# A change to a kernel

A Trainium2 kernel in Tile for eight cores. Each change is traced through the code before it is run; then its result is given, and at the end why.

## The inputs

From the reference program:

~~~python
D_MODEL = 2048
BATCH = 1
SEQ = 256
DEPTH = 1
CTX_LEN = 256
GRID_W = 64
HEAD_DIM = 64
N_Q_HEADS = D_MODEL // (2 * HEAD_DIM)
N_KV_HEADS = N_Q_HEADS // 4
ATTN_WIDTH = N_Q_HEADS * HEAD_DIM
KV_WIDTH = N_KV_HEADS * HEAD_DIM
POOL_WINDOWS = (2, 4, 8, 16)
POOL_GROUPS = len(POOL_WINDOWS)
POOL_WIDTH = D_MODEL - ATTN_WIDTH
POOL_GROUP_DIM = POOL_WIDTH // POOL_GROUPS
MIX_WIDTH = ATTN_WIDTH + POOL_WIDTH
IN_WIDTH = ATTN_WIDTH + 2 * KV_WIDTH + POOL_WIDTH
D_FF = 4 * D_MODEL
WINDOW = 128
BLOCK = 128
ROPE_BASE = 10000.0
N_MOD = 6
EPS = 1e-6
NEG_INF = -1e30
kernel_name = "hymba_style_window_gqa_pool_diffusion_block"
_drawn_inputs = setup_float32
def setup_float32(seed: int = 0) -> dict:
    key = jax.random.key(0)
    ks = jax.random.split(key, 18)
    f32 = jnp.float32
    nrm = lambda k, shape, s: jax.random.normal(k, shape, f32) * s
    return {
        "x": nrm(ks[0], (BATCH, SEQ, D_MODEL), 1.0),
        "c": nrm(ks[1], (BATCH, D_MODEL), 1.0),
        "ctx": nrm(ks[2], (BATCH, CTX_LEN, D_MODEL), 1.0),
        "c_ctx": nrm(ks[3], (D_MODEL,), 1.0),
        "norm_attn_w": 1.0 + nrm(ks[4], (DEPTH, D_MODEL), 0.02),
        "norm_mlp_w": 1.0 + nrm(ks[5], (DEPTH, D_MODEL), 0.02),
        "w_ada": nrm(ks[6], (DEPTH, D_MODEL, N_MOD * D_MODEL), 0.5 * D_MODEL ** -0.5),
        "b_ada": nrm(ks[7], (DEPTH, N_MOD * D_MODEL), 0.02),
        "w_in": nrm(ks[8], (DEPTH, D_MODEL, IN_WIDTH), D_MODEL ** -0.5),
        "attn_sink": nrm(ks[9], (DEPTH, N_Q_HEADS), 1.0),
        "pool_w": nrm(ks[10], (DEPTH, POOL_GROUPS, POOL_GROUP_DIM, POOL_GROUP_DIM), POOL_GROUP_DIM ** -0.5),
        "pool_scale": 1.0 + nrm(ks[11], (DEPTH, POOL_WIDTH), 0.1),
        "w_out": nrm(ks[12], (DEPTH, MIX_WIDTH, D_MODEL), MIX_WIDTH ** -0.5),
        "w_mlp_up": nrm(ks[13], (DEPTH, D_MODEL, D_FF), D_MODEL ** -0.5),
        "w_mlp_down": nrm(ks[14], (DEPTH, D_FF, D_MODEL), D_FF ** -0.5),
        "final_norm_w": 1.0 + nrm(ks[15], (D_MODEL,), 0.02),
    }
def setup_float32(seed=0):
    import zlib
    import numpy as np
    out = dict(_drawn_inputs(seed))
    spreads = {}
    factors = {'ctx': 3.62,
     'norm_attn_w': 8.0,
     'norm_mlp_w': 5.816,
     'attn_sink': 8.0,
     'pool_scale': 2.756,
     'final_norm_w': 2.762}
    for name, (base, spread) in spreads.items():
        noise = np.random.default_rng([zlib.crc32(name.encode()), seed]).standard_normal(out[name].shape)
        drawn = base * np.exp(spread * noise) if base else spread * noise
        out[name] = __import__('jax').numpy.asarray(drawn.astype(out[name].dtype))
    for name, factor in factors.items():
        out[name] = (out[name] * factor).astype(out[name].dtype)
    return out
def setup_inputs():
    return {k: jnp.asarray(v).astype(jnp.bfloat16) for k, v in setup_float32(0).items()}
~~~

## The kernel

This version passes the check below.

~~~python
import numpy as np
import ml_dtypes
import concourse.bass as bass
from concourse import mybir
BF = mybir.dt.bfloat16
H16 = mybir.dt.float16
F32 = mybir.dt.float32
ALU = mybir.AluOpType
ACTF = mybir.ActivationFunctionType
AX = mybir.AxisListType
ALL8 = ("core_a", "core_b", "hbm")
PAIR = ("core_a", "core_b")
EPS = 1e-6
def input_shard_spec():
    return {
        "x": (None, None, ALL8),
        "ctx": (None, None, ALL8),
        "norm_attn_w": (None, ALL8),
        "norm_mlp_w": (None, ALL8),
        "w_in": (None, ALL8, None),
        "attn_sink": (None, ALL8),
        "pool_w": (None, PAIR, None, None),
        "pool_scale": (None, PAIR),
        "w_out": (None, None, ALL8),
        "w_mlp_up": (None, None, ALL8),
        "w_mlp_down": (None, ALL8, None),
    }
def _tables():
    bf = ml_dtypes.bfloat16
    ident = np.eye(128, dtype=np.float32)
    rot = np.zeros((128, 128), np.float32)
    for m in range(128):
        d = m % 32
        if d < 16:
            rot[m + 16, m] = -1.0
        else:
            rot[m - 16, m] = 1.0
    q = np.arange(128)
    mask0 = np.where(q[None, :] > q[:, None], -1e30, 0.0).astype(np.float32)
    mask1 = np.where(q[None, :] < q[:, None], -1e30, 0.0).astype(np.float32)
    tb = np.concatenate([ident, mask0, mask1], axis=1).astype(bf)
    t = np.arange(256)
    inv = 10000.0 ** (-np.arange(0, 32, 2, dtype=np.float32) / np.float32(32))
    inv = inv.astype(np.float32)
    ang = np.zeros((128, 256), np.float32)
    for p in range(128):
        d = p % 64
        pos = (t // 64) if d < 32 else (t % 64)
        ang[p] = pos.astype(np.float32) * inv[d % 16]
    dup = np.zeros((128, 128), np.float32)
    for m in range(128):
        dup[m % 64, m] = 1.0
    t16 = np.concatenate([ident, rot, dup, np.cos(ang), np.sin(ang)], axis=1).astype(np.float16)
    pm = np.zeros((8, 128, 256), np.float32)
    for r in range(8):
        g, h = r // 2, r % 2
        w = (2, 4, 8, 16)[g]
        lo = np.clip(t - w // 2, 0, 256)
        hi = np.clip(t - w // 2 + w, 0, 256)
        s = np.arange(256)[:, None]
        P = ((s >= lo[None]) & (s < hi[None])) / (hi - lo)[None].astype(np.float64)
        P = P - np.eye(256)
        pm[r, :, 0:128] = P[h * 128 : h * 128 + 128, h * 128 : h * 128 + 128]
        halo = P[120:136, h * 128 : h * 128 + 128].copy()
        tok = np.arange(120, 136)
        halo[(tok // 128) == h] = 0
        pm[r, :, 128:256] = np.tile(halo, (8, 1))
    tl = np.zeros((128, 392), np.float32)
    for p in range(128):
        tl[p, 7 + (p % 16) * 8] = 1.0
        tl[p, 136 + (p % 16) * 8 + p // 16] = 1.0
    for j in range(8):
        tl[j, 264 + j : 392 : 8] = 1.0
    ms = np.zeros((128, 128), np.float32)
    for k in range(128):
        ms[k, (k // 8) * 8 : (k // 8) * 8 + 8] = 1.0
    return tb, t16, pm.astype(np.float16), tl.astype(bf), ms
def kernel(tc, ins, outs):
    nc = tc.nc
    tb_np, t16_np, pm_np, tl_np, ms_np = _tables()
    tb_d = nc.inline_tensor(tb_np, name="t_tb")
    t16_d = nc.inline_tensor(t16_np, name="t_t16")
    pm_d = nc.inline_tensor(pm_np, name="t_pm")
    tl_d = nc.inline_tensor(tl_np, name="t_tl")
    ms_d = nc.inline_tensor(ms_np, name="t_ms")
    sync, act, dve, pe = nc.sync, nc.scalar, nc.vector, nc.tensor
    wada = ins["w_ada"][0].rearrange("(p k) (g c) -> p k g c", p=128, g=6)
    SH_A, SC_A, G_A, SH_M, SC_M, G_M = range(6)
    SYNC = mybir.DependencyInfo(mybir.DependencyClass.Sync, mybir.DependencyReason.DATA)
    loads = []
    def ld(out, in_, gate=None, depth=3, track=True):
        i = sync.dma_start(out=out, in_=in_)
        if depth and len(loads) >= depth:
            tc.add_manual_dep(i.ins, loads[-depth].ins.name, SYNC, reason="pace")
        if gate is not None:
            tc.add_manual_dep(i.ins, gate.ins.name, SYNC, reason="gate")
        if track:
            loads.append(i)
        return i
    with tc.sbuf_pool(name="main", bufs=1) as mp, tc.psum_pool(name="ps", bufs=8) as pp, tc.manual_schedule():
        def ps(name, dt=F32):
            return pp.tile([128, 512 if dt == F32 else 1024], dt, tag="ps", name=name)
        tb = mp.tile([128, 384], BF, name="tb")
        t16 = mp.tile([128, 896], H16, name="t16")
        pm = mp.tile([128, 256], H16, name="pm")
        pw = mp.tile([128, 2, 256], BF, name="pw")
        cc_raw = mp.tile([128, 2, 16], BF, name="cc_raw")
        vrow = mp.tile([1, 2306], BF, name="vrow")
        ones = mp.tile([128, 128], BF, name="ones")
        ident = tb[:, 0:128]
        ident16, rotT, dup16 = t16[:, 0:128], t16[:, 128:256], t16[0:64, 256:384]
        cosT, sinT = t16[:, 384:640], t16[:, 640:896]
        wout = mp.tile([128, 16, 256], BF, name="wout")
        wup = [mp.tile([128, 16, 256], BF, name=f"wup{i}") for i in range(4)]
        aT = [mp.tile([128, 8, 128], BF, name=f"aT{h}") for h in range(2)]
        mT = mp.tile([128, 8, 2, 128], BF, name="mT")
        zall = [mp.tile([128, 8, 2, 128], BF, name="zall0"), mp.tile([128, 8, 2, 130], BF, name="zall1")]
        ssall = [mp.tile([8, 128], F32, name=f"ssall{h}") for h in range(2)]
        e0d = mp.tile([128, 8, 4], F32, name="e0d")
        x1r = mp.tile([128, 2, 256], BF, name="x1r")
        gmb = mp.tile([128, 8, 256], BF, name="gmb")
        r4 = [[mp.tile([128, 512], BF, name=f"r4_{h}_{n}") for n in range(4)] for h in range(2)]
        fin = [mp.tile([128, 8, 256], BF, name=f"fin{h}") for h in range(2)]
        xT = mp.tile([128, 2, 256], BF, name="xT")
        mod = mp.tile([128, 6, 2, 2], F32, name="mod")
        vcol = mp.tile([128, 8], F32, name="vcol")
        sC = mp.tile([128, 16, 2], BF, name="sC")
        early = tc.sbuf_pool(name="early", bufs=1)
        ep = early.__enter__()
        xc = ep.tile([128, 4, 256], BF, name="xc")
        win_kv = ep.tile([128, 2, 512], BF, name="win_kv")
        win_q = ep.tile([128, 2, 1024], BF, name="win_q")
        win_u = ep.tile([128, 2, 1024], BF, name="win_u")
        sk = ep.tile([64, 4, 2, 512], H16, name="sk")
        sq = ep.tile([128, 8, 256], H16, name="sq")
        sv = ep.tile([128, 4, 2, 4, 64], H16, name="sv")
        su = ep.tile([128, 4, 2, 256], H16, name="su")
        suh = ep.tile([16, 4, 2, 256], H16, name="suh")
        rk = ep.tile([64, 8, 512], H16, name="rk")
        rq = ep.tile([128, 8, 256], H16, name="rq")
        rv = ep.tile([128, 8, 256], H16, name="rv")
        ru = ep.tile([128, 8, 256], H16, name="ru")
        rb = ep.tile([128, 8, 5], F32, name="rb")
        ruh = ep.tile([128, 256], H16, name="ruh")
        ld(xc[:, 0:2, :], ins["x"][0].rearrange("(t p) f -> p t f", p=128), depth=0)
        pid = sync.partition_id()
        act.dma_start(out=xc[:, 2:4, :], in_=ins["ctx"][0].rearrange("(t p) f -> p t f", p=128))
        wt = mp.tile([128, 512], BF, name="wt")
        epst = mp.tile([128, 1], F32, name="epst")
        dve.memset(epst[:], EPS)
        dve.memset(wt[:], 0.0)
        dve.memset(ones[:], 1.0)
        onef = mp.tile([1, 1], F32, name="onef")
        dve.memset(onef[:], 1.0)
        dmy = mp.tile([128, 4], F32, name="dmy")
        act.activation(dmy[:, 3:4], epst[:], ACTF.Exp)
        act.dma_start(out=cc_raw[:, 0, :], in_=ins["c"][0].rearrange("(p k) -> p k", p=128))
        act.dma_start(out=cc_raw[:, 1, :], in_=ins["c_ctx"].rearrange("(p k) -> p k", p=128))
        act.dma_start(out=tb[:], in_=tb_d[:, :])
        winv = ins["w_in"][0].rearrange("(k p) c -> p k c", p=128)
        ada = {}
        def load_ada(kind, gate=None, depth=3, halves=(0, 1)):
            for hf in halves:
                t = mp.tile([128, 8, 256], BF, tag="ada", bufs=6, name=f"ada{kind}_{hf}")
                ld(t[:], wada[:, hf * 8 : hf * 8 + 8, kind, bass.ds(pid * 256, 256)], gate=gate, depth=depth)
                ada[kind, hf] = t
        def warm(n, name):
            pw_ = ps(f"warm_{name}")
            for _ in range(n):
                pe.matmul(pw_[:], lhsT=wt[:, 0:128], rhs=wt[:], start=True, stop=True)
        G = [list(range(8))]
        shared = [e0d, rk, rq, rv, ru, ruh, rb, mT, x1r, gmb] + aT + zall + ssall + r4[0] + r4[1] + fin
        coll = tc.collective(replica_groups=G, shared_outs=[t[:] for t in shared], sems=30)
        cl = coll.__enter__()
        semi = iter(cl.sems)
        def send(dst, src, pat, rep=True, **kw):
            s = next(semi)
            k = dict(repeat=pat) if rep else dict(rearrange=pat)
            inc = cl.remote_dma_broadcast_einops(dst, src, remote_sem=s, **k, **kw)
            cl.wait_inc(s, inc, acquire=[dst])
        ss = mp.tile([128, 4], F32, name="ss")
        junk = mp.tile([128, 256], BF, name="junk")
        junkd = mp.tile([128, 256], F32, name="junkd")
        ec = mp.tile([128, 32], F32, name="ec")
        for t in range(2):
            dve.scalar_tensor_tensor(junkd[:], xc[:, t, :], 1.0, xc[:, t, :], ALU.mult, ALU.mult, accum_out=ss[:, t : t + 1])
        for t in range(2, 4):
            ss_last = act.activation(junk[:], xc[:, t, :], ACTF.Square, accum_out=ss[:, t : t + 1])
        send(e0d[:], ss[:], "R p f -> S p R f")
        act.activation(ec[:], cc_raw[:].rearrange("p a k -> p (a k)"), ACTF.Exp, scale=-1.0)
        act.activation(dmy[:, 0:1], ec[:, 0:1], ACTF.Sqrt)
        ec1 = mp.tile([128, 32], F32, name="ec1")
        dve.tensor_scalar(ec1[:], ec[:], 1.0, None, ALU.add)
        dve.reciprocal(ec1[:], ec1[:])
        dve.tensor_tensor(
            sC[:].rearrange("p k a -> p a k"), cc_raw[:], ec1[:].rearrange("p (a k) -> p a k", a=2), ALU.mult
        )
        id16 = mp.tile([128, 128], H16, name="id16")
        dve.tensor_copy(id16[:], ident)
        load_ada(SC_A, depth=0)
        ld(vrow[0:1, 1536:1792], ins["norm_attn_w"][0:1, :], depth=0, gate=ss_last)
        ld(
            vrow[0:1, 0:1536].rearrange("o (g c) -> o g c", g=6),
            ins["b_ada"].rearrange("o (g c) -> o g c", g=6)[:, :, bass.ds(pid * 256, 256)],
            depth=0,
        )
        ld(win_kv[:], winv[:, :, 1024:1536], depth=0)
        ld(win_q[:], winv[:, :, 0:1024], depth=0)
        load_ada(SH_A, depth=0, halves=(0,))
        load_ada(SH_A, depth=0, halves=(1,))
        ld(vrow[0:1, 1792:2048], ins["norm_mlp_w"][0:1, :], depth=0)
        ld(vrow[0:1, 2048:2304], ins["pool_scale"][0:1, :], depth=0)
        ld(vrow[0:1, 2304:2306], ins["attn_sink"][0:1, :], depth=0)
        ld(win_u[:], winv[:, :, 1536:2560], depth=0)
        ld(t16[:], t16_d[:, :], depth=0)
        pv = ps("pv")
        def to_col(a, b):
            for i in range(a, min(b, 6)):
                pe.matmul(pv[:, i : i + 1], lhsT=vrow[0:1, 1536 + i * 128 : 1664 + i * 128], rhs=ones[0:1, 0:1], start=True, stop=True)
            if b == 8:
                pe.matmul(pv[:, 6:8], lhsT=ones[0:1, :], rhs=vrow[0:1, 2304:2306], start=True, stop=True)
            dve.tensor_copy(vcol[:, a : min(b, 6)], pv[:, a : min(b, 6)])
            if b == 8:
                dve.tensor_scalar(vcol[:, 6:8], pv[:, 6:8], -1.0, None, ALU.mult)
        pmods = {}
        def ada_mm(kind, hfs=(0, 1)):
            if 0 in hfs:
                pmods[kind] = [ps(f"pmod{kind}_{ft}") for ft in range(2)]
            for hf in hfs:
                for ft in range(2):
                    for k in range(8):
                        pe.matmul(pmods[kind][ft][:, 0:2], lhsT=ada[kind, hf][:, k, ft * 128 : ft * 128 + 128], rhs=sC[:, hf * 8 + k, 0:2], start=(hf == 0 and k == 0), stop=False)
                    if hf:
                        pe.matmul(pmods[kind][ft][:, 0:2], lhsT=vrow[0:1, kind * 256 + ft * 128 : kind * 256 + ft * 128 + 128], rhs=ones[0:1, 0:2], start=False, stop=True)
        def ada_row(kind, k0=0, k1=16):
            if k0 == 0:
                pmods[kind] = ps(f"pmod{kind}")
                pe.matmul(pmods[kind][0:1, 0:256], lhsT=ones[0:1, 0:1], rhs=vrow[0:1, kind * 256 : kind * 256 + 256], start=True, stop=False)
            for k in range(k0, k1):
                pe.matmul(pmods[kind][0:1, 0:256], lhsT=sC[:, k, 0:1], rhs=ada[kind, k // 8][:, k % 8, :], start=False, stop=(k == 15))
            if k1 == 16:
                row = mp.tile([1, 256], F32, tag="mrow", bufs=1, name=f"mrow{kind}")
                dve.tensor_copy(row[:], pmods[kind][0:1, 0:256])
                pmods[kind] = row
        def ada_col(kind, ft):
            if ft == 0:
                pmods[kind] = ps(f"pmod{kind}")
            o = pmods[kind][:, ft : ft + 1]
            for k in range(16):
                pe.matmul(o, lhsT=ada[kind, k // 8][:, k % 8, ft * 128 : ft * 128 + 128], rhs=sC[:, k, 0:1], start=(k == 0), stop=False)
            pe.matmul(o, lhsT=vrow[0:1, kind * 256 + ft * 128 : kind * 256 + ft * 128 + 128], rhs=ones[0:1, 0:1], start=False, stop=True)
        def col_evac(kind):
            dve.tensor_copy(mod[:, kind, :, 0], pmods[kind][:, 0:2])
        def row_to_col(kind):
            row = pmods[kind]
            pc = ps(f"pcol{kind}")
            for ft in range(2):
                pe.matmul(pc[:, ft : ft + 1], lhsT=row[0:1, ft * 128 : ft * 128 + 128], rhs=onef[0:1, 0:1], start=True, stop=True)
            dve.tensor_copy(mod[:, kind, :, 0], pc[:, 0:2])
        warm(10, "a")
        ada_mm(SC_A, (0,))
        warm(6, "b")
        rs = mp.tile([128, 4], F32, name="rs")
        dve.tensor_reduce(rs[:], e0d[:].rearrange("p r t -> p t r"), AX.X, ALU.add)
        act.activation(rs[:], rs[:], ACTF.Sqrt, bias=epst[:], scale=1.0 / 2048)
        dve.reciprocal(rs[:], rs[:])
        xn = ep.tile([128, 4, 256], H16, name="xn")
        for t in range(4):
            if t % 2:
                act.activation(xn[:, t, :], xc[:, t, :], ACTF.Copy, scale=rs[:, t : t + 1])
            else:
                dve.tensor_scalar(xn[:, t, :], xc[:, t, :], rs[:, t : t + 1], None, ALU.mult)
        to_col(0, 2)
        ada_mm(SC_A, (1,))
        amul = mp.tile([128, 2, 2], F32, name="amul")
        for ft in range(2):
            dve.tensor_scalar(amul[:, ft, :], pmods[SC_A][ft][:, 0:2], 1.0, vcol[:, ft : ft + 1], ALU.add, ALU.mult)
        warm(0, "c")
        xnT = []
        for ft in range(2):
            pt = ps(f"pt{ft}", H16)
            for t in range(4):
                pe.transpose(pt[:, t * 128 : t * 128 + 128], xn[:, t, ft * 128 : ft * 128 + 128], id16[:])
            xnT.append(pt)
        warm(0, "d")
        hT = ep.tile([128, 2, 512], H16, name="hT")
        for c in range(2):
            for ft in range(2):
                sl = slice(c * 256, c * 256 + 256)
                if ft:
                    act.activation(hT[:, ft, sl], xnT[ft][:, sl], ACTF.Copy, scale=amul[:, ft, c : c + 1])
                else:
                    dve.tensor_scalar(hT[:, ft, sl], xnT[ft][:, sl], amul[:, ft, c : c + 1], None, ALU.mult)
        for gp in range(2):
            p = ps(f"pk{gp}")
            for kt in range(2):
                pe.matmul(p[:], lhsT=win_kv[:, kt, gp * 128 : gp * 128 + 128], rhs=hT[:, kt, :], start=(kt == 0), stop=(kt == 1))
            for x in range(2):
                (dve.tensor_copy if gp else act.copy)(sk[:, 2 * gp + x, 0, :], p[64 * x : 64 * x + 64, :])
        for gp in (0, 1):
            (dve if gp else nc.gpsimd).tensor_copy(sk[:, 2 * gp : 2 * gp + 2, 1, :], sk[:, 2 * gp : 2 * gp + 2, 0, :])
        send(rk[:], sk[:].rearrange("p g h f -> p (g h) f"), "R p S f -> S p R f", rep=False)
        for i in range(4):
            p = ps(f"pq{i}")
            for j in range(2):
                for kt in range(2):
                    d = i * 2 + j
                    pe.matmul(p[:, j * 256 : j * 256 + 256], lhsT=win_q[:, kt, d * 128 : d * 128 + 128], rhs=hT[:, kt, 0:256], start=(kt == 0), stop=(kt == 1))
            (dve.tensor_copy if i >= 2 else act.copy)(sq[:, 2 * i : 2 * i + 2, :].rearrange("p a b -> p (a b)"), p[:])
        send(rq[:], sq[:], "R p S f -> S p R f", rep=False)
        sb = ep.tile([128, 8, 5], F32, name="sb")
        dve.memset(sb[:], 0.0)
        sh16 = ep.tile([128, 2, 2], H16, name="sh16")
        ada_mm(SH_A)
        for ft in range(2):
            dve.tensor_copy(sh16[:, ft, :], pmods[SH_A][ft][:, 0:2])
        to_col(2, 8)
        pb = ps("pbias")
        for S in range(8):
            for kt in range(2):
                pe.matmul(pb[:, S : S + 1], lhsT=win_q[:, kt, S * 128 : S * 128 + 128], rhs=sh16[:, kt, 0:1], start=(kt == 0), stop=(kt == 1))
        for g in range(4):
            for kt in range(2):
                pe.matmul(pb[0:64, 8 + g * 2 : 10 + g * 2], lhsT=win_kv[:, kt, g * 64 : g * 64 + 64], rhs=sh16[:, kt, :], start=(kt == 0), stop=(kt == 1))
        for g in range(4):
            for kt in range(2):
                pe.matmul(pb[0:64, 16 + g * 2 : 18 + g * 2], lhsT=win_kv[:, kt, 256 + g * 64 : 320 + g * 64], rhs=sh16[:, kt, :], start=(kt == 0), stop=(kt == 1))
        dve.tensor_copy(sb[:, :, 0], pb[:, 0:8])
        for h in range(2):
            dve.tensor_copy(sb[0:64, h::2, 1:3], pb[0:64, 8:16].rearrange("p (g c) -> p g c", g=4))
            sb_last = dve.tensor_copy(sb[0:64, h::2, 3:5], pb[0:64, 16:24].rearrange("p (g c) -> p g c", g=4))
        send(rb[:], sb[:], "R p S f -> S p R f", rep=False)
        load_ada(G_A, depth=0, halves=(0,), gate=sb_last)
        for i in range(2):
            p = ps(f"pvv{i}")
            for j in range(2):
                tt = i * 2 + j
                for kt in range(2):
                    pe.matmul(p[:, j * 256 : j * 256 + 256], lhsT=hT[:, kt, tt * 128 : tt * 128 + 128], rhs=win_kv[:, kt, 256:512], start=(kt == 0), stop=(kt == 1))
            src = p[:].rearrange("p (t g d) -> p g t d", t=2, g=4)
            (dve.tensor_copy if i else act.copy)(sv[:, :, 0, 2 * i : 2 * i + 2, :], src)
        v_last = dve.tensor_copy(sv[:, :, 1, :, :], sv[:, :, 0, :, :])
        send(rv[:], sv[:].rearrange("p g h t d -> p (g h) (t d)"), "R p S f -> S p R f", rep=False)
        ld(pm[:], pm_d[bass.ds(pid, 1), :, :].rearrange("o p c -> (o p) c"), gate=v_last, depth=0)
        ld(pw[:], ins["pool_w"][0, 0].rearrange("(k p) d -> p k d", p=128), depth=0)
        load_ada(G_A, depth=0, halves=(1,))
        load_ada(SC_M, depth=0, halves=(0,))
        def u_proj(tt, engs):
            for n in range(2):
                p = ps(f"pu{tt}{n}")
                for kt in range(2):
                    pe.matmul(p[:], lhsT=hT[:, kt, tt * 128 : tt * 128 + 128], rhs=win_u[:, kt, n * 512 : n * 512 + 512], start=(kt == 0), stop=(kt == 1))
                i = (dve.tensor_copy if engs[n] else act.copy)(su[:, 2 * n : 2 * n + 2, tt, :], p[:].rearrange("p (g c) -> p g c", g=2))
            return i
        u_proj(0, (0, 1))
        upv = ins["w_mlp_up"][0].rearrange("(k p) c -> p k c", p=128)
        def load_up(i, hf, gate=None):
            ld(wup[i][:, hf * 8 : hf * 8 + 8, :], upv[:, hf * 8 : hf * 8 + 8, i * 256 : i * 256 + 256], gate=gate)
        kf = mp.tile([128, 512], H16, name="kf")
        qf = mp.tile([128, 256], H16, name="qf")
        rp = {}
        bsum = mp.tile([128, 5], F32, name="bsum")
        vb16 = mp.tile([64, 2], H16, name="vb16")
        dve.tensor_reduce(bsum[:], rb[:].rearrange("p r f -> p f r"), AX.X, ALU.add)
        dve.tensor_copy(bsum[64:128, 1:3], bsum[0:64, 1:3])
        dve.tensor_copy(vb16[:], bsum[0:64, 3:5])
        def rope_a(psum_sum, name):
            raw = mp.tile([128, 256], H16, name=f"raw_{name}")
            act.activation(raw[:], psum_sum[:, 0:256], ACTF.Identity, bias=bsum[:, 1:2] if name == "k" else bsum[:, 0:1])
            rp[name] = raw
        def rope_b(name, dst):
            raw = rp[name]
            t1 = mp.tile([128, 256], H16, name=f"t1_{name}")
            t2 = mp.tile([128, 256], H16, name=f"t2_{name}")
            dve.tensor_tensor(t1[:], raw[:], cosT, ALU.mult)
            pr = ps(f"prot_{name}")
            pe.matmul(pr[:, 0:256], lhsT=rotT, rhs=raw[:], start=True, stop=True)
            dve.tensor_tensor(t2[:], pr[:, 0:256], sinT, ALU.mult)
            dve.tensor_tensor(dst, t1[:], t2[:], ALU.add)
        pk = ps("pksum")
        for r in range(8):
            pe.matmul(pk[:], lhsT=dup16, rhs=rk[:, r, :], start=(r == 0), stop=(r == 7))
        rope_a(pk, "k")
        pq = ps("pqsum")
        for r in range(8):
            pe.matmul(pq[:, 0:256], lhsT=ident16, rhs=rq[:, r, :], start=(r == 0), stop=(r == 7))
        rope_a(pq, "q")
        act.activation(kf[:, 256:512], pk[:, 256:512], ACTF.Identity, bias=bsum[:, 2:3])
        rope_b("k", kf[:, 0:256])
        rope_b("q", qf[:])
        for n in range(2):
            p = ps(f"puh{n}")
            for kt in range(2):
                pe.matmul(p[0:16, :], lhsT=hT[:, kt, 120:136], rhs=win_u[:, kt, n * 512 : n * 512 + 512], start=(kt == 0), stop=(kt == 1))
            src = p[0:16, :].rearrange("p (g c) -> p g c", g=2)
            act.copy(suh[:, 2 * n : 2 * n + 2, 0, :], src)
        nc.gpsimd.tensor_copy(suh[:, :, 1, :], suh[:, :, 0, :])
        send(ruh[:], suh[:].rearrange("p g h c -> p (g h) c"), "R p S f -> S (R p) f", rep=False)
        u_last = u_proj(1, (0, 0))
        act.activation(dmy[:, 1:2], rs[:, 0:1], ACTF.Exp)
        send(ru[:], su[:].rearrange("p g h c -> p (g h) c"), "R p S f -> S p R f", rep=False)
        load_ada(SC_M, gate=u_last, halves=(1,))
        wov = ins["w_out"][0].rearrange("(k p) c -> p k c", p=128)
        for hf in (1, 0):
            ld(wout[:, hf * 8 : hf * 8 + 8, :], wov[:, hf * 8 : hf * 8 + 8, :])
        pt = ps("pt_raw", BF)
        for ft in range(2):
            for t in range(2):
                pe.transpose(pt[:, ft * 256 + t * 128 : ft * 256 + t * 128 + 128], xc[:, t, ft * 128 : ft * 128 + 128], ident)
        dve.tensor_copy(xT[:].rearrange("p a b -> p (a b)"), pt[:, 0:512])
        def v_sum():
            p = ps("pvsum")
            for r in range(8):
                pe.matmul(p[:, 0:256], lhsT=ident16, rhs=rv[:, r, :], start=(r == 0), stop=False)
            for t in range(4):
                pe.matmul(p[:, t * 64 : t * 64 + 64], lhsT=vb16[:, t // 2 : t // 2 + 1].to_broadcast([64, 128]), rhs=ident16[0:64, 0:64], start=False, stop=(t == 3))
            return p
        V = mp.tile([128, 4, 64], BF, name="V")
        units = [(tq, hd) for tq in range(2) for hd in range(2)]
        S, P = {}, {}
        sm = mp.tile([128, 4, 4], F32, name="sm")
        for i, (tq, hd) in enumerate(units):
            hs = slice(hd * 64, hd * 64 + 64)
            s = ps(f"s{tq}{hd}")
            pe.matmul(s[:], lhsT=qf[hs, tq * 128 : tq * 128 + 128], rhs=kf[hs, :], start=True, stop=False)
            o = 128 if tq == 0 else 0
            pe.matmul(s[:, o : o + 128], lhsT=ident, rhs=tb[:, 128 + tq * 128 : 256 + tq * 128], start=False, stop=True)
            S[tq, hd] = s
            if i == 2:
                ada_col(G_A, 0)
        pvs = v_sum()
        def sink_w(tq):
            ts = slice(2 * tq, 2 * tq + 2)
            dve.tensor_tensor(sm[:, 3, ts], sm[:, 1, ts], vcol[:, 6:8], ALU.subtract)
            act.activation(sm[:, 3, ts], sm[:, 3, ts], ACTF.Exp)
        def p_sums(tq):
            ts = slice(2 * tq, 2 * tq + 2)
            dve.tensor_tensor(sm[:, 2, ts], sm[:, 2, ts], sm[:, 3, ts], ALU.add)
            dve.reciprocal(sm[:, 2, ts], sm[:, 2, ts])
        for i, (tq, hd) in enumerate(units):
            s = S[tq, hd]
            dve.reduce_max(sm[:, 0, i : i + 1], s[:], AX.X)
            dve.tensor_scalar(sm[:, 1, i : i + 1], sm[:, 0, i : i + 1], -0.125, vcol[:, 6 + hd : 7 + hd], ALU.mult, ALU.min)
            Pt = mp.tile([128, 512], BF, tag="P", bufs=4, name=f"P{tq}{hd}")
            act.activation(Pt[:], s[:], ACTF.Exp, bias=sm[:, 1, i : i + 1], scale=0.125, accum_out=sm[:, 2, i : i + 1])
            P[tq, hd] = Pt
            if i == 2:
                act.copy(V[:], pvs[:, 0:256].rearrange("p (t d) -> p t d", t=4))
            if i % 2:
                sink_w(tq)
        PT = {}
        def p_transpose(i):
            tq, hd = units[i]
            pT = ps(f"pT{tq}{hd}", BF)
            for kt in range(4):
                pe.transpose(pT[:, kt * 128 : kt * 128 + 128], P[tq, hd][:, kt * 128 : kt * 128 + 128], ident)
            PT[i] = mp.tile([128, 4, 128], BF, name=f"PT{i}")
            (act.copy if i == 2 else dve.tensor_copy)(PT[i][:].rearrange("p k q -> p (k q)"), pT[:, 0:512])
        attnT = [mp.tile([128, 128], BF, name=f"attnT{tq}") for tq in range(2)]
        ot = [mp.tile([128, 128], BF, name=f"ot{tq}") for tq in range(2)]
        po = [None, None]
        def pv_mm(tq):
            po[tq] = ps(f"po{tq}")
            for hd in range(2):
                for kt in range(4):
                    pe.matmul(po[tq][:, hd * 64 : hd * 64 + 64], lhsT=PT[2 * tq + hd][:, kt, :], rhs=V[:, kt, :], start=(kt == 0), stop=(kt == 3))
        def pv_norm(tq):
            for hd in range(2):
                sc = sm[:, 2, 2 * tq + hd : 2 * tq + hd + 1]
                hs = slice(hd * 64, hd * 64 + 64)
                if tq:
                    act.activation(ot[tq][:, hs], po[tq][:, hs], ACTF.Copy, scale=sc)
                else:
                    dve.tensor_scalar(ot[tq][:, hs], po[tq][:, hs], sc, None, ALU.mult)
        def pv_out(tq):
            pt = ps(f"pot{tq}", BF)
            pe.transpose(pt[:, 0:128], ot[tq][:], ident)
            at_last = (act.copy if tq else dve.tensor_copy)(attnT[tq][:], pt[:, 0:128])
            send(aT[tq][:], attnT[tq][:], "R p t -> S p R t")
            return at_last
        pooled = mp.tile([128, 2, 128], BF, name="pooled")
        mixed = mp.tile([128, 2, 128], BF, name="mixed")
        pp_ = [ps("ppool0"), ps("ppool1")]
        def pool_mm(halo):
            for ct in range(2):
                p = pp_[ct][:, 0:128]
                if halo:
                    pe.matmul(p, lhsT=ruh[:, ct * 128 : ct * 128 + 128], rhs=pm[:, 128:256], start=False, stop=True)
                else:
                    for r in range(8):
                        pe.matmul(p, lhsT=ru[:, r, ct * 128 : ct * 128 + 128], rhs=pm[:, 0:128], start=(r == 0), stop=False)
        def pool_mix():
            pmx = ps("pmix")
            for dt in range(2):
                for ct in range(2):
                    pe.matmul(pmx[:, dt * 128 : dt * 128 + 128], lhsT=pw[:, ct, dt * 128 : dt * 128 + 128], rhs=pooled[:, ct, :], start=(ct == 0), stop=(ct == 1))
            for dt in range(2):
                act.activation(mixed[:, dt, :], pmx[:, dt * 128 : dt * 128 + 128], ACTF.Copy, scale=vcol[:, 4 + dt : 5 + dt])
        p_transpose(0)
        p_transpose(1)
        pool_mm(False)
        pool_mm(True)
        pv_mm(0)
        for ct in range(2):
            dve.tensor_copy(pooled[:, ct, :], pp_[ct][:, 0:128])
        p_transpose(2)
        p_sums(0)
        pv_norm(0)
        pool_mix()
        send(mT[:], mixed[:], "R p d t -> S p R d t")
        p_transpose(3)
        ada_col(G_A, 1)
        pv_out(0)
        pv_mm(1)
        p_sums(1)
        pv_norm(1)
        ada_col(SC_M, 0)
        warm(2, "e")
        at_last = pv_out(1)
        col_evac(G_A)
        load_up(0, 0, gate=at_last)
        load_up(0, 1)
        act.activation(dmy[:, 2:3], sm[:, 2, 0:1], ACTF.Sqrt)
        early.__exit__(None, None, None)
        late = tc.sbuf_pool(name="late", bufs=1, reuse_waits="tile")
        lp = late.__enter__()
        wdn = [lp.tile([128, 8, 512], BF, name=f"wdn{i}") for i in range(4)]
        s4 = [[lp.tile([128, 512], BF, name=f"s4_{h}_{n}") for n in range(4)] for h in range(2)]
        tl = lp.tile([128, 392], BF, name="tl")
        ms = lp.tile([128, 128], F32, name="ms")
        wf8 = lp.tile([8, 256], BF, name="wf8")
        E8 = tl[0:8, 264:392]
        dnv = ins["w_mlp_down"][0].rearrange("(m p) f -> p m f", p=128)
        def load_dn(n):
            for hf in range(2):
                ld(wdn[n][:, hf * 4 : hf * 4 + 4, :], dnv[:, hf * 4 : hf * 4 + 4, n * 512 : n * 512 + 512])
        mmul = mp.tile([128, 2], F32, name="mmul")
        ada_col(SC_M, 1)
        col_evac(SC_M)
        for f2 in range(2):
            dve.tensor_scalar(mmul[:, f2 : f2 + 1], mod[:, SC_M, f2, 0:1], 1.0, vcol[:, 2 + f2 : 3 + f2], ALU.add, ALU.mult)
        ones8 = mp.tile([8, 128], F32, name="ones8")
        dve.memset(ones8[:], 1.0)
        sx1 = mp.tile([128, 2, 256], BF, name="sx1")
        x1 = [mp.tile([128, 2, 128], F32, name=f"x1_{h}") for h in range(2)]
        x1b = [mp.tile([128, 2, 128], BF, name=f"x1b_{h}") for h in range(2)]
        sqx = [mp.tile([128, 2, 128], BF, name=f"sqx_{h}") for h in range(2)]
        zs = [mp.tile([128, 2, 128], BF, name=f"zs_{h}") for h in range(2)]
        shs = mp.tile([128, 2, 2], BF, name="shs")
        dve.memset(shs[:], 0.0)
        def ss_send(h):
            pss = ps(f"pss{h}")
            for ft in range(2):
                pe.matmul(pss[0:1, 0:128], lhsT=ones[:, 0:1], rhs=sqx[h][:, ft, :], start=(ft == 0), stop=(ft == 1))
            ssrow = mp.tile([1, 128], F32, name=f"ssrow{h}")
            dve.tensor_copy(ssrow[:], pss[0:1, 0:128])
            send(ssall[h][:], ssrow[:], "R p f -> S (R p) f")
        rstb = [mp.tile([128, 128], F32, name=f"rstb{h}") for h in range(2)]
        def rstd_bcast(h):
            prs = ps(f"prs{h}")
            pe.matmul(prs[:, 0:128], lhsT=ones8[:], rhs=ssall[h][:], start=True, stop=True)
            act.activation(rstb[h][:], prs[:, 0:128], ACTF.Sqrt, bias=epst[:], scale=1.0 / 2048)
            dve.reciprocal(rstb[h][:], rstb[h][:])
        for h in range(2):
            hs = slice(h * 128, h * 128 + 128)
            py = [ps(f"py{h}{ft}") for ft in range(2)]
            for ft in range(2):
                fs = slice(ft * 128, ft * 128 + 128)
                for k in range(8):
                    g, dt = k // 2, k % 2
                    pe.matmul(py[ft][:, 0:128], lhsT=wout[:, 8 + k, fs], rhs=mT[:, 2 * g + h, dt, :], start=(k == 0), stop=False)
                for k in range(8):
                    pe.matmul(py[ft][:, 0:128], lhsT=wout[:, k, fs], rhs=aT[h][:, k, :], start=False, stop=(k == 7))
                dve.scalar_tensor_tensor(x1[h][:, ft, :], py[ft][:, 0:128], mod[:, G_A, ft, 0:1], xT[:, ft, hs], ALU.mult, ALU.add)
                z_last = act.activation(zs[h][:, ft, :], x1[h][:, ft, :], ACTF.Copy, scale=mmul[:, ft : ft + 1])
            send(zall[h][:, :, :, 0:128], zs[h][:], "R p d t -> S p R d t")
            if h == 1:
                load_up(1, 0, gate=z_last)
                load_up(1, 1)
                load_ada(SH_M)
            act.activation(sqx[h][:], x1[h][:], ACTF.Square)
            dve.tensor_copy(x1b[h][:], x1[h][:])
            if h == 1:
                ss_send(0)
        ss_send(1)
        actT = lp.tile([128, 8, 256], BF, name="actT")
        bm = mp.tile([128, 8], F32, name="bm")
        gmb_done = []
        pu = {}
        def up_mm(m, h, nz=None, ks=(0, 16)):
            nz = nz or (129 if h == 1 else 128)
            if ks[0] == 0:
                pu[m, h] = ps(f"pup{m}{h}")
            for k in range(*ks):
                pe.matmul(pu[m, h][:, 0:nz], lhsT=wup[m // 2][:, k, (m % 2) * 128 : (m % 2) * 128 + 128], rhs=zall[h][:, k // 2, k % 2, 0:nz], start=(k == 0), stop=(k == 15))
        uts = {}
        def up_scale(m):
            for h in range(2):
                uts[m, h] = mp.tile([128, 128], F32, tag="ut", bufs=8, name=f"ut{m}{h}")
                dve.tensor_tensor(uts[m, h][:], pu[m, h][:, 0:128], rstb[h][:], ALU.mult)
        def up_act(m):
            for h in range(2):
                r = mp.tile([128, 128], F32, tag="ur", bufs=2, name=f"ur{m}{h}")
                act.activation(r[:], uts[m, h][:], ACTF.Relu, bias=bm[:, m : m + 1])
                act.activation(actT[:, m, h * 128 : h * 128 + 128], r[:], ACTF.Square)
        def up_evac(m):
            dve.tensor_copy(bm[:, m : m + 1], pu[m, 1][:, 128:129])
            up_scale(m)
            up_act(m)
        def x1_send():
            for h in range(2):
                pt = ps(f"pt_x1{h}", BF)
                for ft in range(2):
                    pe.transpose(pt[:, ft * 128 : ft * 128 + 128], x1b[h][:, ft, :], ident)
                act.copy(sx1[:, h, :], pt[:, 0:256])
            send(x1r[:], sx1[:], "R (S a) h f -> S (R a) h f", rep=False)
        def bias_mm(m):
            pbm = ps(f"pbm{m}")
            for k in range(16):
                pe.matmul(pbm[:, 0:1], lhsT=wup[m // 2][:, k, (m % 2) * 128 : (m % 2) * 128 + 128], rhs=zall[1][:, k // 2, k % 2, 128:129], start=(k == 0), stop=(k == 15))
            dve.tensor_copy(bm[:, m : m + 1], pbm[:, 0:1])
        up_mm(0, 0)
        up_mm(1, 0)
        rstd_bcast(0)
        up_mm(0, 1, 128)
        up_mm(1, 1, 128)
        rstd_bcast(1)
        x1_send()
        for m in (0, 1):
            up_scale(m)
        up_mm(2, 0)
        up_mm(3, 0)
        up_mm(2, 1, 128)
        up_scale(2)
        ada_col(SH_M, 0)
        ada_col(SH_M, 1)
        col_evac(SH_M)
        dve.tensor_copy(shs[:, :, 0:1], mod[:, SH_M, :, 0:1])
        send(zall[1][:, :, :, 128:130], shs[:], "R p d t -> S p R d t")
        up_mm(3, 1, 128)
        up_scale(3)
        for i in range(4, 8):
            load_up(i // 2, i % 2)
        load_ada(G_M)
        load_dn(0)
        ld(tl[:], tl_d[:, :], depth=0, track=False)
        ld(ms[:], ms_d[:, :], depth=0, track=False)
        ld(wf8[:], ins["final_norm_w"].rearrange("(j f) -> j f", j=8), depth=0, track=False)
        for n in range(1, 4):
            load_dn(n)
        for ks in ((0, 8), (8, 16)):
            up_mm(4, 0, ks=ks)
            up_mm(5, 0, ks=ks)
        for m in range(4):
            bias_mm(m)
            up_act(m)
        for m in (4, 5):
            up_mm(m, 1)
            up_evac(m)
        for m in (6, 7):
            up_mm(m, 0)
            up_mm(m, 1)
            up_evac(m)
            if m == 7:
                pg = ps("pg")
                for ft in range(2):
                    pe.matmul(pg[:, ft * 128 : ft * 128 + 128], lhsT=gcol[:, ft : ft + 1].to_broadcast([128, 128]), rhs=ident, start=True, stop=True)
                gms = mp.tile([128, 256], BF, name="gms")
                dve.tensor_copy(gms[:], pg[:, 0:256])
                send(gmb[:], gms[:], "R p f -> S p R f")
            if m == 6:
                ada_col(G_M, 0)
                ada_col(G_M, 1)
                col_evac(G_M)
                gcol = mp.tile([128, 2], BF, name="gcol")
                dve.tensor_copy(gcol[:], mod[:, G_M, :, 0])
        wfr = lp.tile([128, 256], F32, name="wfr")
        def owner_prep():
            p = ps("pwf")
            pe.matmul(p[:, 0:256], lhsT=E8, rhs=wf8[:], start=True, stop=True)
            act.copy(wfr[:], p[:, 0:256])
        fs2 = [mp.tile([128, 2], F32, name=f"fs{h}") for h in range(2)]
        px2 = [None, None]
        xw = [None, None]
        def tail_a(h, ns, first, last):
            if first:
                px2[h] = ps(f"px2{h}")
                pe.matmul(px2[h][:, 0:256], lhsT=tl[:, 136:264], rhs=x1r[:, h, :], start=True, stop=False)
            p = px2[h]
            for j in ns:
                pe.matmul(p[:, 0:256], lhsT=tl[:, 7 - j : 135 - j], rhs=r4[h][j // 2][:, (j % 2) * 256 : (j % 2) * 256 + 256], start=False, stop=(last and j == ns[-1]))
            if last:
                act.activation(junk[:], p[:, 0:256], ACTF.Square, accum_out=fs2[h][:, 0:1])
                xw[h] = lp.tile([128, 256], F32, name=f"xw{h}")
                dve.tensor_tensor(xw[h][:], p[:, 0:256], wfr[:], ALU.mult)
        def tail_b(h, parts=1):
            pf = ps(f"pf{h}")
            pe.matmul(pf[:, 0:1], lhsT=ms[:], rhs=fs2[h][:, 0:1], start=True, stop=True)
            act.activation(fs2[h][:, 1:2], pf[:, 0:1], ACTF.Sqrt, bias=epst[:], scale=1.0 / 2048)
            dve.reciprocal(fs2[h][:, 1:2], fs2[h][:, 1:2])
            fo = mp.tile([128, 256], BF, name=f"fo{h}")
            dve.tensor_scalar(fo[:], xw[h][:], fs2[h][:, 1:2], None, ALU.mult)
            ov = outs[0][0, h * 128 : h * 128 + 128, :].rearrange("(t a) (j f) -> (a j) t f", a=16, j=8)
            w = 128 // parts
            for q in range(parts):
                sl = slice(q * w, q * w + w)
                send(fin[h][sl], fo[sl, :], "R p f -> S p R f")
                (act if q else sync).dma_start(out=ov[sl], in_=fin[h][sl])
        dorder = [(0, 0), (0, 1), (1, 0), (2, 0), (3, 0), (1, 1), (2, 1), (3, 1)]
        for i, (n, h) in enumerate(dorder):
            parts = 2 if i == 7 else 1
            w = 512 // parts
            for q in range(parts):
                cs_ = slice(q * w, q * w + w)
                p = ps(f"pd{n}{h}{q}")
                for m in range(8):
                    pe.matmul(p[:, 0:w], lhsT=actT[:, m, h * 128 : h * 128 + 128], rhs=wdn[n][:, m, cs_], start=(m == 0), stop=(m == 7))
                    if i == 6 and m == 1:
                        tail_a(0, list(range(8)), True, True)
                    if i == 6 and m == 5:
                        tail_b(0)
                gv = gmb[:].rearrange("p a b -> p (a b)")[:, n * 512 + q * w : n * 512 + q * w + w]
                dve.tensor_tensor(s4[h][n][:, cs_], p[:, 0:w], gv, ALU.mult)
                send(r4[h][n][:, cs_], s4[h][n][:, cs_], "R (S a) f -> S (R a) f", rep=False)
            if i == 3:
                owner_prep()
        tail_a(1, list(range(6)), True, False)
        tail_a(1, [6, 7], False, True)
        tail_b(1, 2)
        coll.__exit__(None, None, None)
        late.__exit__(None, None, None)
~~~

## The check

Each version is built for the chip and then run in the instruction-level simulator with its race detector on. The run must end, and the outputs must be finite and agree with the reference within bounds. A version can fail by a data race, a semaphore race, a deadlock, NaN or inf, wrong values, a read of memory that it has not written, or a refusal by the build. The simulator fills memory that was never written with NaN and refuses most reads of bytes that still belong to an earlier tile. Tile gives a tile its slot at its first write; tiles of one tag take their slots in the order in which the code first writes them, while other ready work may be reordered; a deadlock over slots is found when the kernel is built.

## Change 1, to the kernel above

~~~diff
--- before.py
+++ after.py
@@ -28,13 +28,6 @@
 def _tables():
     bf = ml_dtypes.bfloat16
     ident = np.eye(128, dtype=np.float32)
-    rot = np.zeros((128, 128), np.float32)
-    for m in range(128):
-        d = m % 32
-        if d < 16:
-            rot[m + 16, m] = -1.0
-        else:
-            rot[m - 16, m] = 1.0
     q = np.arange(128)
     mask0 = np.where(q[None, :] > q[:, None], -1e30, 0.0).astype(np.float32)
     mask1 = np.where(q[None, :] < q[:, None], -1e30, 0.0).astype(np.float32)
@@ -47,10 +40,7 @@
         d = p % 64
         pos = (t // 64) if d < 32 else (t % 64)
         ang[p] = pos.astype(np.float32) * inv[d % 16]
-    dup = np.zeros((128, 128), np.float32)
-    for m in range(128):
-        dup[m % 64, m] = 1.0
-    t16 = np.concatenate([ident, rot, dup, np.cos(ang), np.sin(ang)], axis=1).astype(np.float16)
+    t16 = np.concatenate([np.cos(ang), np.sin(ang)], axis=1).astype(np.float16)
     pm = np.zeros((8, 128, 256), np.float32)
     for r in range(8):
         g, h = r // 2, r % 2
@@ -101,15 +91,17 @@
         def ps(name, dt=F32):
             return pp.tile([128, 512 if dt == F32 else 1024], dt, tag="ps", name=name)
         tb = mp.tile([128, 384], BF, name="tb")
-        t16 = mp.tile([128, 896], H16, name="t16")
+        t16 = mp.tile([128, 512], H16, name="t16")
         pm = mp.tile([128, 256], H16, name="pm")
         pw = mp.tile([128, 2, 256], BF, name="pw")
         cc_raw = mp.tile([128, 2, 16], BF, name="cc_raw")
         vrow = mp.tile([1, 2306], BF, name="vrow")
         ones = mp.tile([128, 128], BF, name="ones")
         ident = tb[:, 0:128]
-        ident16, rotT, dup16 = t16[:, 0:128], t16[:, 128:256], t16[0:64, 256:384]
-        cosT, sinT = t16[:, 384:640], t16[:, 640:896]
+        cosT, sinT = t16[:, 0:256], t16[:, 256:512]
+        id16 = mp.tile([128, 128], H16, name="id16")
+        rot16 = mp.tile([128, 128], H16, name="rot16")
+        dup16 = mp.tile([64, 128], H16, name="dup16")
         wout = mp.tile([128, 16, 256], BF, name="wout")
         wup = [mp.tile([128, 16, 256], BF, name=f"wup{i}") for i in range(4)]
         aT = [mp.tile([128, 8, 128], BF, name=f"aT{h}") for h in range(2)]
@@ -142,9 +134,11 @@
         ru = ep.tile([128, 8, 256], H16, name="ru")
         rb = ep.tile([128, 8, 5], F32, name="rb")
         ruh = ep.tile([128, 256], H16, name="ruh")
-        ld(xc[:, 0:2, :], ins["x"][0].rearrange("(t p) f -> p t f", p=128), depth=0)
         pid = sync.partition_id()
+        act.dma_start(out=xc[:, 0:2, :], in_=ins["x"][0].rearrange("(t p) f -> p t f", p=128))
         act.dma_start(out=xc[:, 2:4, :], in_=ins["ctx"][0].rearrange("(t p) f -> p t f", p=128))
+        act.dma_start(out=cc_raw[:, 0, :], in_=ins["c"][0].rearrange("(p k) -> p k", p=128))
+        act.dma_start(out=cc_raw[:, 1, :], in_=ins["c_ctx"].rearrange("(p k) -> p k", p=128))
         wt = mp.tile([128, 512], BF, name="wt")
         epst = mp.tile([128, 1], F32, name="epst")
         dve.memset(epst[:], EPS)
@@ -154,9 +148,6 @@
         dve.memset(onef[:], 1.0)
         dmy = mp.tile([128, 4], F32, name="dmy")
         act.activation(dmy[:, 3:4], epst[:], ACTF.Exp)
-        act.dma_start(out=cc_raw[:, 0, :], in_=ins["c"][0].rearrange("(p k) -> p k", p=128))
-        act.dma_start(out=cc_raw[:, 1, :], in_=ins["c_ctx"].rearrange("(p k) -> p k", p=128))
-        act.dma_start(out=tb[:], in_=tb_d[:, :])
         winv = ins["w_in"][0].rearrange("(k p) c -> p k c", p=128)
         ada = {}
         def load_ada(kind, gate=None, depth=3, halves=(0, 1)):
@@ -195,9 +186,15 @@
         dve.tensor_tensor(
             sC[:].rearrange("p k a -> p a k"), cc_raw[:], ec1[:].rearrange("p (a k) -> p a k", a=2), ALU.mult
         )
-        id16 = mp.tile([128, 128], H16, name="id16")
         dve.tensor_copy(id16[:], ident)
+        for x in range(2):
+            dve.tensor_copy(dup16[:, 64 * x : 64 * x + 64], ident[0:64, 0:64])
+        rv4 = rot16[:].rearrange("p (b x d) -> p b x d", b=4, x=2)
+        iv4 = ident.rearrange("p (b x d) -> p b x d", b=4, x=2)
+        dve.tensor_scalar(rv4[:, :, 0, :], iv4[:, :, 1, :], -1.0, None, ALU.mult)
+        dve.tensor_copy(rv4[:, :, 1, :], iv4[:, :, 0, :])
         load_ada(SC_A, depth=0)
+        ld(tb[:], tb_d[:, :], depth=0)
         ld(vrow[0:1, 1536:1792], ins["norm_attn_w"][0:1, :], depth=0, gate=ss_last)
         ld(
             vrow[0:1, 0:1536].rearrange("o (g c) -> o g c", g=6),
@@ -211,7 +208,6 @@
         ld(vrow[0:1, 1792:2048], ins["norm_mlp_w"][0:1, :], depth=0)
         ld(vrow[0:1, 2048:2304], ins["pool_scale"][0:1, :], depth=0)
         ld(vrow[0:1, 2304:2306], ins["attn_sink"][0:1, :], depth=0)
-        ld(win_u[:], winv[:, :, 1536:2560], depth=0)
         ld(t16[:], t16_d[:, :], depth=0)
         pv = ps("pv")
         def to_col(a, b):
@@ -298,8 +294,9 @@
             for x in range(2):
                 (dve.tensor_copy if gp else act.copy)(sk[:, 2 * gp + x, 0, :], p[64 * x : 64 * x + 64, :])
         for gp in (0, 1):
-            (dve if gp else nc.gpsimd).tensor_copy(sk[:, 2 * gp : 2 * gp + 2, 1, :], sk[:, 2 * gp : 2 * gp + 2, 0, :])
+            k_last = (dve if gp else nc.gpsimd).tensor_copy(sk[:, 2 * gp : 2 * gp + 2, 1, :], sk[:, 2 * gp : 2 * gp + 2, 0, :])
         send(rk[:], sk[:].rearrange("p g h f -> p (g h) f"), "R p S f -> S p R f", rep=False)
+        ld(win_u[:], winv[:, :, 1536:2560], depth=0, gate=k_last)
         for i in range(4):
             p = ps(f"pq{i}")
             for j in range(2):
@@ -308,6 +305,16 @@
                     pe.matmul(p[:, j * 256 : j * 256 + 256], lhsT=win_q[:, kt, d * 128 : d * 128 + 128], rhs=hT[:, kt, 0:256], start=(kt == 0), stop=(kt == 1))
             (dve.tensor_copy if i >= 2 else act.copy)(sq[:, 2 * i : 2 * i + 2, :].rearrange("p a b -> p (a b)"), p[:])
         send(rq[:], sq[:], "R p S f -> S p R f", rep=False)
+        for i in range(2):
+            p = ps(f"pvv{i}")
+            for j in range(2):
+                tt = i * 2 + j
+                for kt in range(2):
+                    pe.matmul(p[:, j * 256 : j * 256 + 256], lhsT=hT[:, kt, tt * 128 : tt * 128 + 128], rhs=win_kv[:, kt, 256:512], start=(kt == 0), stop=(kt == 1))
+            src = p[:].rearrange("p (t g d) -> p g t d", t=2, g=4)
+            (dve.tensor_copy if i else act.copy)(sv[:, :, 0, 2 * i : 2 * i + 2, :], src)
+        v_last = dve.tensor_copy(sv[:, :, 1, :, :], sv[:, :, 0, :, :])
+        act.activation(dmy[:, 1:2], rs[:, 0:1], ACTF.Exp)
         sb = ep.tile([128, 8, 5], F32, name="sb")
         dve.memset(sb[:], 0.0)
         sh16 = ep.tile([128, 2, 2], H16, name="sh16")
@@ -330,17 +337,8 @@
             dve.tensor_copy(sb[0:64, h::2, 1:3], pb[0:64, 8:16].rearrange("p (g c) -> p g c", g=4))
             sb_last = dve.tensor_copy(sb[0:64, h::2, 3:5], pb[0:64, 16:24].rearrange("p (g c) -> p g c", g=4))
         send(rb[:], sb[:], "R p S f -> S p R f", rep=False)
+        send(rv[:], sv[:].rearrange("p g h t d -> p (g h) (t d)"), "R p S f -> S p R f", rep=False)
         load_ada(G_A, depth=0, halves=(0,), gate=sb_last)
-        for i in range(2):
-            p = ps(f"pvv{i}")
-            for j in range(2):
-                tt = i * 2 + j
-                for kt in range(2):
-                    pe.matmul(p[:, j * 256 : j * 256 + 256], lhsT=hT[:, kt, tt * 128 : tt * 128 + 128], rhs=win_kv[:, kt, 256:512], start=(kt == 0), stop=(kt == 1))
-            src = p[:].rearrange("p (t g d) -> p g t d", t=2, g=4)
-            (dve.tensor_copy if i else act.copy)(sv[:, :, 0, 2 * i : 2 * i + 2, :], src)
-        v_last = dve.tensor_copy(sv[:, :, 1, :, :], sv[:, :, 0, :, :])
-        send(rv[:], sv[:].rearrange("p g h t d -> p (g h) (t d)"), "R p S f -> S p R f", rep=False)
         ld(pm[:], pm_d[bass.ds(pid, 1), :, :].rearrange("o p c -> (o p) c"), gate=v_last, depth=0)
         ld(pw[:], ins["pool_w"][0, 0].rearrange("(k p) d -> p k d", p=128), depth=0)
         load_ada(G_A, depth=0, halves=(1,))
@@ -352,7 +350,6 @@
                     pe.matmul(p[:], lhsT=hT[:, kt, tt * 128 : tt * 128 + 128], rhs=win_u[:, kt, n * 512 : n * 512 + 512], start=(kt == 0), stop=(kt == 1))
                 i = (dve.tensor_copy if engs[n] else act.copy)(su[:, 2 * n : 2 * n + 2, tt, :], p[:].rearrange("p (g c) -> p g c", g=2))
             return i
-        u_proj(0, (0, 1))
         upv = ins["w_mlp_up"][0].rearrange("(k p) c -> p k c", p=128)
         def load_up(i, hf, gate=None):
             ld(wup[i][:, hf * 8 : hf * 8 + 8, :], upv[:, hf * 8 : hf * 8 + 8, i * 256 : i * 256 + 256], gate=gate)
@@ -374,16 +371,16 @@
             t2 = mp.tile([128, 256], H16, name=f"t2_{name}")
             dve.tensor_tensor(t1[:], raw[:], cosT, ALU.mult)
             pr = ps(f"prot_{name}")
-            pe.matmul(pr[:, 0:256], lhsT=rotT, rhs=raw[:], start=True, stop=True)
+            pe.matmul(pr[:, 0:256], lhsT=rot16[:], rhs=raw[:], start=True, stop=True)
             dve.tensor_tensor(t2[:], pr[:, 0:256], sinT, ALU.mult)
             dve.tensor_tensor(dst, t1[:], t2[:], ALU.add)
         pk = ps("pksum")
         for r in range(8):
-            pe.matmul(pk[:], lhsT=dup16, rhs=rk[:, r, :], start=(r == 0), stop=(r == 7))
+            pe.matmul(pk[:], lhsT=dup16[:], rhs=rk[:, r, :], start=(r == 0), stop=(r == 7))
         rope_a(pk, "k")
         pq = ps("pqsum")
         for r in range(8):
-            pe.matmul(pq[:, 0:256], lhsT=ident16, rhs=rq[:, r, :], start=(r == 0), stop=(r == 7))
+            pe.matmul(pq[:, 0:256], lhsT=id16[:], rhs=rq[:, r, :], start=(r == 0), stop=(r == 7))
         rope_a(pq, "q")
         act.activation(kf[:, 256:512], pk[:, 256:512], ACTF.Identity, bias=bsum[:, 2:3])
         rope_b("k", kf[:, 0:256])
@@ -396,8 +393,8 @@
             act.copy(suh[:, 2 * n : 2 * n + 2, 0, :], src)
         nc.gpsimd.tensor_copy(suh[:, :, 1, :], suh[:, :, 0, :])
         send(ruh[:], suh[:].rearrange("p g h c -> p (g h) c"), "R p S f -> S (R p) f", rep=False)
-        u_last = u_proj(1, (0, 0))
-        act.activation(dmy[:, 1:2], rs[:, 0:1], ACTF.Exp)
+        u_proj(0, (0, 1))
+        u_last = u_proj(1, (0, 1))
         send(ru[:], su[:].rearrange("p g h c -> p (g h) c"), "R p S f -> S p R f", rep=False)
         load_ada(SC_M, gate=u_last, halves=(1,))
         wov = ins["w_out"][0].rearrange("(k p) c -> p k c", p=128)
@@ -411,9 +408,9 @@
         def v_sum():
             p = ps("pvsum")
             for r in range(8):
-                pe.matmul(p[:, 0:256], lhsT=ident16, rhs=rv[:, r, :], start=(r == 0), stop=False)
+                pe.matmul(p[:, 0:256], lhsT=id16[:], rhs=rv[:, r, :], start=(r == 0), stop=False)
             for t in range(4):
-                pe.matmul(p[:, t * 64 : t * 64 + 64], lhsT=vb16[:, t // 2 : t // 2 + 1].to_broadcast([64, 128]), rhs=ident16[0:64, 0:64], start=False, stop=(t == 3))
+                pe.matmul(p[:, t * 64 : t * 64 + 64], lhsT=vb16[:, t // 2 : t // 2 + 1].to_broadcast([64, 128]), rhs=id16[0:64, 0:64], start=False, stop=(t == 3))
             return p
         V = mp.tile([128, 4, 64], BF, name="V")
         units = [(tq, hd) for tq in range(2) for hd in range(2)]
~~~

### Trace

1. The hunks, in order.
 - `_tables`: `rot` and `dup` go; `t16` becomes cos and sin only, [128, 512].
 - Tiles: `t16` shrinks to 512 columns; `cosT`/`sinT` move to 0:256 and 256:512; `id16`, `rot16` and `dup16` [64, 128] are declared in `mp`.
 - Early loads: x moves from `ld` on sync to `act.dma_start`; the two `cc_raw` loads move up; `act.dma_start(out=tb[:], ...)` is removed.
 - After `sC`: `id16`, `dup16` and `rot16` are built by DVE from `ident`; `ld(tb[:], tb_d[:, :], depth=0)` is added after `load_ada(SC_A, depth=0)`.
 - `win_u` load moves after the `rk` send, gated on `k_last`.
 - The `pvv` block moves before the SH_A block; the `dmy` Exp moves with it; the `rv` send stays after the `rb` send.
 - `u_proj(0)` moves after the `ruh` send; `u_proj(1)` uses engines (0, 1).
 - Matmul operands `rotT`, `dup16`, `ident16` become the new tiles.

2. Is the shortened table cut at the right columns? The array is cos (256) then sin (256), 512 columns; `t16[:, 0:256]` and `t16[:, 256:512]` match. The load `ld(t16[:], t16_d[:, :])` is [128, 512] on both sides. No remaining line names `rotT` or `ident16`. Closed.

3. Does the construction of `rot16` give the old table? Columns are viewed as b = 4, x = 2, d = 16. For x = 0, column m = 32b + d takes minus identity column m + 16, so row m + 16 holds -1. Old rule: d < 16 gives `rot[m + 16, m] = -1.0`. For x = 1, column m takes identity column m - 16, so row m - 16 holds 1; same as the old rule. For m = 0, row 16 is -1; for m = 127, row 111 is 1. `dup16` has identity 64 by 64 in both halves: row m % 64 in column m. The algebra is right, provided `ident` holds the identity when DVE reads it.

4. Who writes `ident` before these reads? `ident = tb[:, 0:128]`. Writers of `tb` in the old code: one, `act.dma_start(out=tb[:], in_=tb_d[:, :])`, placed after the `cc_raw` loads and therefore ahead of `dve.tensor_copy(id16[:], ident)`. The diff deletes that line. The new writer is `ld(tb[:], tb_d[:, :], depth=0)`.

5. Where does the new writer stand against the reads? The order in the changed block is:
 `dve.tensor_copy(id16[:], ident)`
 `dve.tensor_copy(dup16[:, 64 * x : 64 * x + 64], ident[0:64, 0:64])` for x = 0, 1
 `dve.tensor_scalar(rv4[:, :, 0, :], iv4[:, :, 1, :], -1.0, ...)`
 `dve.tensor_copy(rv4[:, :, 1, :], iv4[:, :, 0, :])`
 `load_ada(SC_A, depth=0)`
 `ld(tb[:], tb_d[:, :], depth=0)`
 All five readers come first in the code. Dependencies are taken from the access history as instructions are traced, so when the first copy is traced, `tb` has no write in its history and no read-after-write wait can be formed. The later DMA instead gets a write-after-read edge on the five DVE reads. That edge fixes the wrong order on every schedule: the reads complete, then the table lands.

6. Could another mechanism bring the load ahead? The load sits on sync and the reads on DVE, so queues alone would not settle it; but the write-after-read edge does, and `tc.manual_schedule()` is in force. `ld` with `depth=0` and no gate adds no manual edge. `tb` sits in `mp` with bufs=1 and has no earlier tile of its name, so no earlier contents are legitimate. It also has its slot given at its first write, which is this later load. The bytes read are thus never written by the kernel at that moment. This one stays open and leads to failure: unwritten memory, filled with NaN, is read into `id16`, `dup16` and `rot16`.

7. What would follow were the read let through? `id16` serves `pe.transpose(pt[...], xn[...], id16[:])`, and `xnT`, `hT`, and every projection depend on it. The read itself stands earlier than any NaN result.

8. Moved loads. x now goes to `xc[:, 0:2, :]` from the ACT queue and ctx to `xc[:, 2:4, :]`; disjoint, and the squares on DVE follow in code order. `cc_raw` is written before `act.activation(ec[:], ...)`. `pid` is taken before its first use in `load_ada`. Closed.

9. `win_u` after the gate: the loop leaves `k_last` as the gp = 1 copy, on GpSimd, from SBUF `sk` to SBUF `sk`. Its first readers are the `puh` matmuls, later in code. The gated load depends on nothing after it: `k_last` needs only `sk`, from `hT` and `win_kv`, whose loads stand earlier on sync. Closed.

10. PSUM slots around the moved `pvv` block: tag `ps` has 8 slots. `pvv0` and `pvv1` are evacuated by ACT and DVE immediately after their matmuls, ahead of `pmod` for SH_A and `pbias`. Tiles held across are `pv` (until `to_col(2, 8)`) only. Worst span: `pv`, two `pmod`, `pbias`, `pvv` pair; six. The copies into `sv` need no later instruction. No slot cycle appears.

11. Semaphores: each `send` takes the next of `cl.sems`. Order stays rk, rq, rb, rv, ruh, ru, with one semaphore each; count unchanged. The moved `u_proj(0)` writes `su[:, :, 0, :]` before the `ru` send reads `su`. `rs` is complete before the moved Exp, which reads it only for the table switch. Closed.

12. Weighing: the rearranged matmul operands, gate and block moves all close. The single fault is the reads of `ident` traced before the only load of `tb`; it is certain on every schedule and comes earlier than any numerical consequence. The forecast is that the check stops on a read of memory never written, at `dve.tensor_copy(id16[:], ident)`, with NaN as its symptom only if the read itself were passed over.

Verdict before the run: it reads memory that it has not written, or goes out of bounds (chance of passing: 3 in 100).

### Result

The version read memory that it had not written, or went out of bounds.

~~~text
concourse.bass_interp.WorkerFailure: Worker process crashed during simulation: 1 (exit code 1), 2 (exit code 1), 3 (exit code 1), 4 (exit code 1), 5 (exit code 1), 6 (exit code 1), 7 (exit code 1), 8 (exit code 1)
Worker 1 raised RuntimeError: Attempt to read data for sbuf tensor tb_102 (id: 6) accessed memory that's uninitialized
(The other workers' errors are in this exception's `raised`, and on stderr.)
~~~

## Trying a fix

Steps 4 to 6 found this fault. The message's `tb_102` on worker 1 is the tile `tb`, uninitialized when DVE reads `ident`; its only writer, `ld(tb[:], tb_d[:, :], depth=0)`, is traced later. The load must precede all five reads and can stay on sync after `load_ada(SC_A, depth=0)`.

~~~diff
--- before.py
+++ after.py
@@ -187,4 +187,6 @@
             sC[:].rearrange("p k a -> p a k"), cc_raw[:], ec1[:].rearrange("p (a k) -> p a k", a=2), ALU.mult
         )
+        load_ada(SC_A, depth=0)
+        ld(tb[:], tb_d[:, :], depth=0)
         dve.tensor_copy(id16[:], ident)
         for x in range(2):
@@ -194,6 +196,4 @@
         dve.tensor_scalar(rv4[:, :, 0, :], iv4[:, :, 1, :], -1.0, None, ALU.mult)
         dve.tensor_copy(rv4[:, :, 1, :], iv4[:, :, 0, :])
-        load_ada(SC_A, depth=0)
-        ld(tb[:], tb_d[:, :], depth=0)
         ld(vrow[0:1, 1536:1792], ins["norm_attn_w"][0:1, :], depth=0, gate=ss_last)
         ld(
~~~

With the load traced first, each of the five DVE reads waits for the DMA, and later transposes and masks see the same tile. The two `ada` loads and the `tb` load carry no gate, so DVE waits on nothing that needs DVE. Tile counts and semaphore order stay the same. The remaining risk is a fault in the moved `win_u`, `pvv` or `u_proj` blocks that the early stop hid; their orders look acyclic, so a pass is likely. Chance of passing: 88 in 100.

The patched version passed the check.

The patched version passed in the simulator and was not run on a chip. The run confirms that the five reads of `ident` now follow the `tb` load. The patch cures the fault by swapping issue order in the code, adds no manual edge, and gives up no part of the change. The moved `win_u`, `pvv` and `u_proj` blocks passed together with it; no run tested them alone.

## Why change 1 failed

Deciding rule, from the language's dependency tracking: waits come from the access history as instructions are traced, so a read traced before any write of its tile gets no wait on a later load. Before the change, the ACT load of `tb` in front of the `id16` copy protected it, and `dup16` and the rotation table came from a loaded table. The result on a chip could not be trusted: the three tiles would be built from whatever bytes SBUF held.

The trace in hindsight. The forecast was right. Steps 4 and 5 decided it. Steps 9 and 10 hold false words. Step 10 says `pvv0` and `pvv1` are evacuated "ahead of `pmod` for SH_A and `pbias`", yet counts "`pv`, two `pmod`, `pbias`, `pvv` pair; six"; by its own order the pair is gone. The two `pmod` tiles are read by the `sh16` copies and `pv` by `to_col(2, 8)` before `pbias` is written, so in code order at most three are held at once, `pv` and the two `pmod`. Step 9 places the gp = 1 copy, which `k_last` names, "on GpSimd"; by `(dve if gp else nc.gpsimd)` it runs on DVE. Step 9 also puts the loads behind `hT` on sync, while x and ctx now come by `act.dma_start`. Both leave its conclusion about the gate unchanged, since those loads too stand earlier in the code. Step 10's closure on slots was borne out when the failing version was built, since its run reached the simulation. The failing run stopped before step 9's gate was reached; the patched version, which keeps those lines, passed with it in the simulator.

To carry over. When a change moves or replaces the load of a constant tile and adds copies derived from it, check that the load is traced before the first read through every alias, here `ident` for `tb`. A load traced later is ordered behind the read.
